# Kernel opening reworked: PE warm-up matmuls, first RMS norm summed in two parts, small constants loaded on the sync queue, and a new order of the first modulation steps

A Trainium2 kernel in Tile, reviewed for correctness before it was run.

## The reference

~~~python
import jax
import jax.numpy as jnp
from jax import lax
import numpy as np
D_MODEL = 1024
BATCH = 1
SEQ = 512
DEPTH = 2
GRID_W = 64
CTX_LEN = 256
HEAD_DIM = 64
ROPE_BASE = 10000.0
EPS = 1e-6
NEG_INF = -1e30
Q_BLOCK = 128
MLA_HEADS = 8
MLA_NOPE = 64
MLA_ROPE = 32
MLA_V = 64
MLA_Q_RANK = 256
MLA_KV_RANK = 128
MLA_IN = MLA_Q_RANK + MLA_KV_RANK + MLA_ROPE
NA_HEADS = 8
NA_KR_MAX = 8
NA_KC = 16
NA_CB = 16
NA_KB = 2 * NA_KC
SWA_HEADS = 16
SWA_KV_HEADS = 2
SWA_WINDOW = 128
SWA_BLOCK = 128
D_FF = (-(-8 * D_MODEL // 3) + 255) // 256 * 256
EVEN_IN = MLA_IN + 3 * NA_HEADS * HEAD_DIM
EVEN_OUT = MLA_HEADS * MLA_V + NA_HEADS * HEAD_DIM
ODD_IN = (SWA_HEADS + 2 * SWA_KV_HEADS) * HEAD_DIM
ODD_OUT = SWA_HEADS * HEAD_DIM
N_EVEN = (DEPTH + 1) // 2
N_ODD = DEPTH // 2
kernel_name = 'hybrid_mla_natten_swa_dit'
def rms_norm(x, gain=None):
    xf = x.astype(jnp.float32)
    y = xf * lax.rsqrt(jnp.mean(xf * xf, axis=-1, keepdims=True) + EPS)
    if gain is not None:
        y = y * gain.astype(jnp.float32)
    return y.astype(x.dtype)
def modulate(x, shift, scale):
    return rms_norm(x) * (1 + scale) + shift
def axial_rope(x, rows, cols):
    half = x.shape[-1] // 2
    inv = ROPE_BASE ** (-jnp.arange(0, half, 2, dtype=jnp.float32) / half)
    def rot(xa, pos):
        ang = pos.astype(jnp.float32)[:, None] * inv
        cos = jnp.cos(ang)[None, :, None, :]
        sin = jnp.sin(ang)[None, :, None, :]
        x1, x2 = jnp.split(xa.astype(jnp.float32), 2, axis=-1)
        return jnp.concatenate([x1 * cos - x2 * sin, x1 * sin + x2 * cos], axis=-1)
    xr, xc = jnp.split(x, 2, axis=-1)
    return jnp.concatenate([rot(xr, rows), rot(xc, cols)], axis=-1).astype(x.dtype)
def swiglu(h, w_gate_up, w_down):
    g, u = jnp.split(h @ w_gate_up, 2, axis=-1)
    return (jax.nn.silu(g) * u) @ w_down
def mla_heads(p_lat, p_ctx, rows, cols, q_norm, kv_norm, w_q_up, w_uk, w_uv, ctx_out):
    b, s = p_lat.shape[:2]
    n_ctx = p_ctx.shape[1]
    scale = (MLA_NOPE + MLA_ROPE) ** -0.5
    def queries(p, rotate):
        q = rms_norm(p[..., :MLA_Q_RANK], q_norm) @ w_q_up
        q = q.reshape(p.shape[0], p.shape[1], MLA_HEADS, MLA_NOPE + MLA_ROPE)
        q_nope, q_rope = q[..., :MLA_NOPE], q[..., MLA_NOPE:]
        if rotate:
            q_rope = axial_rope(q_rope, rows, cols)
        return jnp.einsum('bshn,hcn->bshc', q_nope, w_uk), q_rope
    def keys(p, rotate):
        c_kv = rms_norm(p[..., MLA_Q_RANK:MLA_Q_RANK + MLA_KV_RANK], kv_norm)
        k_rope = p[..., MLA_Q_RANK + MLA_KV_RANK:][:, :, None, :]
        if rotate:
            k_rope = axial_rope(k_rope, rows, cols)
        return c_kv, k_rope[:, :, 0]
    def attend(q_lat, q_rope, c_kv, k_rope):
        sc = jnp.einsum('bqhc,bkc->bhqk', q_lat, c_kv) + jnp.einsum('bqhr,bkr->bhqk', q_rope, k_rope)
        p = jax.nn.softmax(sc.astype(jnp.float32) * scale, axis=-1).astype(c_kv.dtype)
        return jnp.einsum('bhqk,bkc->bqhc', p, c_kv)
    ckv_c, kr_c = keys(p_ctx, False)
    ckv_l, kr_l = keys(p_lat, True)
    ckv_all = jnp.concatenate([ckv_c, ckv_l], axis=1)
    kr_all = jnp.concatenate([kr_c, kr_l], axis=1)
    ql, qr = queries(p_lat, True)
    nb = s // Q_BLOCK
    def to_blocks(t):
        return t.reshape(b, nb, Q_BLOCK, *t.shape[2:]).swapaxes(0, 1)
    o = lax.map(lambda a: attend(a[0], a[1], ckv_all, kr_all), (to_blocks(ql), to_blocks(qr)))
    o = o.swapaxes(0, 1).reshape(b, s, MLA_HEADS, MLA_KV_RANK)
    o_lat = jnp.einsum('bshc,hcv->bshv', o, w_uv).reshape(b, s, MLA_HEADS * MLA_V)
    o_ctx = None
    if ctx_out:
        qlc, qrc = queries(p_ctx, False)
        oc = attend(qlc, qrc, ckv_c, kr_c)
        o_ctx = jnp.einsum('bshc,hcv->bshv', oc, w_uv).reshape(b, n_ctx, MLA_HEADS * MLA_V)
    return o_lat, o_ctx
def na_heads(q, k, v, qc, kc, vc, rel_bias, ctx_out):
    b, s, h, d = q.shape
    n_ctx = kc.shape[1]
    n_rows = s // GRID_W
    kr = min(NA_KR_MAX, n_rows)
    n_cb = GRID_W // NA_CB
    scale = d ** -0.5
    qcol = np.arange(GRID_W).reshape(n_cb, NA_CB)
    q_start = np.clip(qcol - NA_KC // 2, 0, GRID_W - NA_KC)
    kb_start = np.clip(np.arange(n_cb) * NA_CB - NA_KC // 2, 0, GRID_W - NA_KB)
    kcol = kb_start[:, None] + np.arange(NA_KB)
    col_ok = (kcol[:, None, :] >= q_start[..., None]) & (kcol[:, None, :] < q_start[..., None] + NA_KC)
    dc_idx = np.clip(kcol[:, None, :] - qcol[..., None] + NA_KC - 1, 0, 2 * NA_KC - 2)
    col_bias = rel_bias[:, :, dc_idx].astype(jnp.float32)
    kg = k.reshape(b, n_rows, GRID_W, h, d)
    vg = v.reshape(b, n_rows, GRID_W, h, d)
    q_rows = q.reshape(b, n_rows, n_cb, NA_CB, h, d).swapaxes(0, 1)
    def row(args):
        r, qr = args
        rs = jnp.clip(r - kr // 2, 0, n_rows - kr)
        k_blk = lax.dynamic_slice_in_dim(kg, rs, kr, axis=1)[:, :, kcol]
        v_blk = lax.dynamic_slice_in_dim(vg, rs, kr, axis=1)[:, :, kcol]
        s_lat = jnp.einsum('bnqhd,bknmhd->bhnqkm', qr, k_blk).astype(jnp.float32) * scale
        dr_idx = rs + jnp.arange(kr) - r + NA_KR_MAX - 1
        s_lat = s_lat + col_bias[:, dr_idx].transpose(0, 2, 3, 1, 4)[None]
        s_lat = jnp.where(col_ok[:, :, None, :], s_lat, NEG_INF).reshape(b, h, n_cb, NA_CB, kr * NA_KB)
        s_ctx = jnp.einsum('bnqhd,bchd->bhnqc', qr, kc).astype(jnp.float32) * scale
        p = jax.nn.softmax(jnp.concatenate([s_ctx, s_lat], axis=-1), axis=-1).astype(v.dtype)
        p_lat = p[..., n_ctx:].reshape(b, h, n_cb, NA_CB, kr, NA_KB)
        return (jnp.einsum('bhnqc,bchd->bnqhd', p[..., :n_ctx], vc)
                + jnp.einsum('bhnqkm,bknmhd->bnqhd', p_lat, v_blk))
    o = lax.map(row, (jnp.arange(n_rows), q_rows))
    o_lat = o.swapaxes(0, 1).reshape(b, s, h * d)
    o_ctx = None
    if ctx_out:
        sc = jnp.einsum('bqhd,bkhd->bhqk', qc, kc).astype(jnp.float32) * scale
        pc = jax.nn.softmax(sc, axis=-1).astype(vc.dtype)
        o_ctx = jnp.einsum('bhqk,bkhd->bqhd', pc, vc).reshape(b, n_ctx, h * d)
    return o_lat, o_ctx
def swa_heads(q, k, v, qc, kc, vc, sinks, ctx_out):
    b, s, h, d = q.shape
    kvh = k.shape[2]
    g = h // kvh
    n_ctx = kc.shape[1]
    scale = d ** -0.5
    nb = s // SWA_BLOCK
    n_side = -(-SWA_WINDOW // SWA_BLOCK)
    pad = n_side * SWA_BLOCK
    kw = (2 * n_side + 1) * SWA_BLOCK
    def windows(t):
        tp = jnp.pad(t, ((0, 0), (pad, pad), (0, 0), (0, 0))).reshape(b, nb + 2 * n_side, SWA_BLOCK, kvh, d)
        return jnp.concatenate([tp[:, j:j + nb] for j in range(2 * n_side + 1)], axis=2).swapaxes(0, 1)
    q_pos = jnp.arange(s).reshape(nb, SWA_BLOCK)
    k_pos = (jnp.arange(nb)[:, None] - n_side) * SWA_BLOCK + jnp.arange(kw)[None, :]
    sink_col = sinks.astype(jnp.float32).reshape(kvh, g, 1, 1)
    def attend(qb, kb, vb, band_ok):
        tq = qb.shape[1]
        qg = qb.reshape(b, tq, kvh, g, d)
        s_ctx = jnp.einsum('bqkgd,bckd->bkgqc', qg, kc).astype(jnp.float32) * scale
        parts = [jnp.broadcast_to(sink_col, (b, kvh, g, tq, 1)), s_ctx]
        if kb is not None:
            s_lat = jnp.einsum('bqkgd,bmkd->bkgqm', qg, kb).astype(jnp.float32) * scale
            parts.append(jnp.where(band_ok, s_lat, NEG_INF))
        p = jax.nn.softmax(jnp.concatenate(parts, axis=-1), axis=-1).astype(vc.dtype)
        o = jnp.einsum('bkgqc,bckd->bqkgd', p[..., 1:1 + n_ctx], vc)
        if kb is not None:
            o = o + jnp.einsum('bkgqm,bmkd->bqkgd', p[..., 1 + n_ctx:], vb)
        return o.reshape(b, tq, h * d)
    def block(args):
        qb, kb, vb, qp, kp = args
        ok = (jnp.abs(kp[None, :] - qp[:, None]) <= SWA_WINDOW) & (kp >= 0)[None, :] & (kp < s)[None, :]
        return attend(qb, kb, vb, ok)
    q_blocks = q.reshape(b, nb, SWA_BLOCK, h, d).swapaxes(0, 1)
    o = lax.map(block, (q_blocks, windows(k), windows(v), q_pos, k_pos))
    o_lat = o.swapaxes(0, 1).reshape(b, s, h * d)
    o_ctx = attend(qc, None, None, None) if ctx_out else None
    return o_lat, o_ctx
def even_mixer(a_lat, a_ctx, rows, cols, w_in, q_norm, kv_norm, w_q_up, w_uk, w_uv, rel_bias, w_out, ctx_out):
    b, s, _ = a_lat.shape
    n_ctx = a_ctx.shape[1]
    p_lat = a_lat @ w_in
    p_ctx = a_ctx @ w_in
    o_mla_lat, o_mla_ctx = mla_heads(p_lat[..., :MLA_IN], p_ctx[..., :MLA_IN], rows, cols,
                                     q_norm, kv_norm, w_q_up, w_uk, w_uv, ctx_out)
    na_l = p_lat[..., MLA_IN:].reshape(b, s, 3, NA_HEADS, HEAD_DIM)
    na_c = p_ctx[..., MLA_IN:].reshape(b, n_ctx, 3, NA_HEADS, HEAD_DIM)
    o_na_lat, o_na_ctx = na_heads(na_l[:, :, 0], na_l[:, :, 1], na_l[:, :, 2],
                                  na_c[:, :, 0], na_c[:, :, 1], na_c[:, :, 2], rel_bias, ctx_out)
    o_lat = jnp.concatenate([o_mla_lat, o_na_lat], axis=-1) @ w_out
    o_ctx = jnp.concatenate([o_mla_ctx, o_na_ctx], axis=-1) @ w_out if ctx_out else None
    return o_lat, o_ctx
def odd_mixer(a_lat, a_ctx, rows, cols, w_in, sinks, w_out, ctx_out):
    b, s, _ = a_lat.shape
    n_ctx = a_ctx.shape[1]
    def split(p, t):
        q = p[..., :SWA_HEADS * HEAD_DIM].reshape(b, t, SWA_HEADS, HEAD_DIM)
        kv = p[..., SWA_HEADS * HEAD_DIM:].reshape(b, t, 2, SWA_KV_HEADS, HEAD_DIM)
        return q, kv[:, :, 0], kv[:, :, 1]
    q, k, v = split(a_lat @ w_in, s)
    q = axial_rope(q, rows, cols)
    k = axial_rope(k, rows, cols)
    qc, kc, vc = split(a_ctx @ w_in, n_ctx)
    o_lat, o_ctx = swa_heads(q, k, v, qc, kc, vc, sinks, ctx_out)
    return o_lat @ w_out, (o_ctx @ w_out if ctx_out else None)
def setup_inputs(seed: int = 0) -> dict:
    key = jax.random.key(seed)
    ks = jax.random.split(key, 20)
    nrm = jax.random.normal
    f32 = jnp.float32
    return {
        'x': nrm(ks[0], (BATCH, SEQ, D_MODEL), f32),
        'c': nrm(ks[1], (BATCH, D_MODEL), f32),
        'ctx': nrm(ks[2], (BATCH, CTX_LEN, D_MODEL), f32),
        'c_ctx': nrm(ks[3], (D_MODEL,), f32),
        'mod_w': nrm(ks[4], (DEPTH, D_MODEL, 6 * D_MODEL), f32) * (0.5 * D_MODEL ** -0.5),
        'mod_b': nrm(ks[5], (DEPTH, 6 * D_MODEL), f32) * 0.02,
        'even_w_in': nrm(ks[6], (N_EVEN, D_MODEL, EVEN_IN), f32) * D_MODEL ** -0.5,
        'mla_q_norm': 1.0 + 0.02 * nrm(ks[7], (N_EVEN, MLA_Q_RANK), f32),
        'mla_kv_norm': 1.0 + 0.02 * nrm(ks[8], (N_EVEN, MLA_KV_RANK), f32),
        'mla_w_q_up': nrm(ks[9], (N_EVEN, MLA_Q_RANK, MLA_HEADS * (MLA_NOPE + MLA_ROPE)), f32) * MLA_Q_RANK ** -0.5,
        'mla_w_uk': nrm(ks[10], (N_EVEN, MLA_HEADS, MLA_KV_RANK, MLA_NOPE), f32) * MLA_NOPE ** -0.5,
        'mla_w_uv': nrm(ks[11], (N_EVEN, MLA_HEADS, MLA_KV_RANK, MLA_V), f32) * MLA_KV_RANK ** -0.5,
        'na_rel_bias': 0.2 * nrm(ks[12], (N_EVEN, NA_HEADS, 2 * NA_KR_MAX - 1, 2 * NA_KC - 1), f32),
        'even_w_out': nrm(ks[13], (N_EVEN, EVEN_OUT, D_MODEL), f32) * EVEN_OUT ** -0.5,
        'odd_w_in': nrm(ks[14], (N_ODD, D_MODEL, ODD_IN), f32) * D_MODEL ** -0.5,
        'swa_sinks': nrm(ks[15], (N_ODD, SWA_HEADS), f32),
        'odd_w_out': nrm(ks[16], (N_ODD, ODD_OUT, D_MODEL), f32) * ODD_OUT ** -0.5,
        'ffn_w_gate_up': nrm(ks[17], (DEPTH, D_MODEL, 2 * D_FF), f32) * D_MODEL ** -0.5,
        'ffn_w_down': nrm(ks[18], (DEPTH, D_FF, D_MODEL), f32) * D_FF ** -0.5,
        'final_norm': 1.0 + 0.02 * nrm(ks[19], (D_MODEL,), f32),
    }
def reference(x, c, ctx, c_ctx, mod_w, mod_b, even_w_in, mla_q_norm, mla_kv_norm, mla_w_q_up, mla_w_uk,
              mla_w_uv, na_rel_bias, even_w_out, odd_w_in, swa_sinks, odd_w_out, ffn_w_gate_up, ffn_w_down,
              final_norm):
    s = x.shape[1]
    t = jnp.arange(s, dtype=jnp.int32)
    rows, cols = t // GRID_W, t % GRID_W
    h_lat, h_ctx = x, ctx
    silu_c = jax.nn.silu(c)[:, None, :]
    silu_cc = jax.nn.silu(c_ctx)[None, None, :]
    for l in range(DEPTH):
        ctx_out = l < DEPTH - 1
        sh_a, sc_a, g_a, sh_f, sc_f, g_f = jnp.split(silu_c @ mod_w[l] + mod_b[l], 6, axis=-1)
        csh_a, csc_a, cg_a, csh_f, csc_f, cg_f = jnp.split(silu_cc @ mod_w[l] + mod_b[l], 6, axis=-1)
        a_lat = modulate(h_lat, sh_a, sc_a)
        a_ctx = modulate(h_ctx, csh_a, csc_a)
        if l % 2 == 0:
            e = l // 2
            o_lat, o_ctx = even_mixer(a_lat, a_ctx, rows, cols, even_w_in[e], mla_q_norm[e], mla_kv_norm[e],
                                      mla_w_q_up[e], mla_w_uk[e], mla_w_uv[e], na_rel_bias[e], even_w_out[e],
                                      ctx_out)
        else:
            o = l // 2
            o_lat, o_ctx = odd_mixer(a_lat, a_ctx, rows, cols, odd_w_in[o], swa_sinks[o], odd_w_out[o], ctx_out)
        h_lat = h_lat + g_a * o_lat
        h_lat = h_lat + g_f * swiglu(modulate(h_lat, sh_f, sc_f), ffn_w_gate_up[l], ffn_w_down[l])
        if ctx_out:
            h_ctx = h_ctx + cg_a * o_ctx
            h_ctx = h_ctx + cg_f * swiglu(modulate(h_ctx, csh_f, csc_f), ffn_w_gate_up[l], ffn_w_down[l])
    return rms_norm(h_lat, final_norm)
_drawn_inputs = setup_inputs
def setup_inputs(seed=0):
    import zlib
    import numpy as np
    out = dict(_drawn_inputs(seed))
    spreads = {}
    factors = {'mla_q_norm': 8.0,
     'mla_kv_norm': 8.0,
     'na_rel_bias': 8.0,
     'swa_sinks': 28.791,
     'final_norm': 8.108}
    for name, (base, spread) in spreads.items():
        noise = np.random.default_rng([zlib.crc32(name.encode()), seed]).standard_normal(out[name].shape)
        drawn = base * np.exp(spread * noise) if base else spread * noise
        out[name] = jnp.asarray(drawn.astype(out[name].dtype))
    for name, factor in factors.items():
        out[name] = (out[name] * factor).astype(out[name].dtype)
    return out
~~~

## The kernel before

This version passed the check below.

Parts that the change does not touch are left out, as marked.

~~~python
from collections import deque
from contextlib import ExitStack, contextmanager
import numpy as np
import concourse.bass as bass
from concourse import mybir
from concourse._compat import with_exitstack
F32 = mybir.dt.float32
F32R = mybir.dt.float32r
AF = mybir.ActivationFunctionType
ALU = mybir.AluOpType
P = 128
D = 1024
KT = D // P
NL = 512
NX = 256
NT = NL + NX
GW = 64
NBLK = 4
EPS = 1e-6
BIG = -1e30
NFF = 22
DIRECT = (2, 3)
FIRST_STEPS = (5, 10), (6, 12)
CHUNKS = ((0, 4), (4, 4), (8, 4), (12, 4), (16, 4), (20, 2)), ((0, 3), (3, 3), (6, 4), (10, 4), (14, 4), (18, 4))
MLA_SCALE = 96.0 ** -0.5
LOWEST = -3.0e38
LATS = slice(0, NL)
CTXS = slice(NL, NT)
HT = NT // 2
TOK1, TOK2 = slice(0, HT), slice(HT, NT)
BUFS = dict(b=24, part=4, st=12, wr=3, wh=3, wl=3, p=8, ph=4, pl=4, sm=10, nb=2)
SIZES = dict(b=3072, st=3072, p=3072, nb=3072, wr=4096, wh=4096, wl=4096, ph=2048, pl=2048, sm=96)
PBUFS = dict(s=3, t=2, o=1, d=2)
LAG = 1
EV = "dr"
QF = 0
LQ, EACH = 50, 0
NR = "nb"
PE_MODS = ((0, 1), (0, 0), (0, 5))
KEEP = 1
OUTQ = 1
E1, EF = 1, 1
ORDER = ("2", "n3", "m", "")
AFTER = "012k5r678"
PACE = (3, 3, 3, 3, 5, 5, 5, 6, 5, 5, 3, 2)
KC = (1, 1, 0)
VP = 0
PT = (("p", "p", "p", "wr"), ("p", "p", "p", "wr"), ("p",))
COPY = ("vva", "vvva", "vva")
L3 = 50
SCHED = dict(schedule_with_timeline_sim=True)
TURN = ("ttd", "ttd", "td")
LOWER = 150
LOE = {(0, 2, 0): None, (0, 2, 1): None, (0, 5, 0): None, (0, 5, 1): 1, (1, 2, 0): None, (1, 2, 1): None, (1, 5, 0): None, (1, 5, 1): None}
PATTERN = ("fbsfbsfbbsfs",) * 3
BG = (0, 0, 0, 0, 0)
LATE = ((0, 1, 3, 5, 7), ()), (0,) * 4 + (1, 2, 2, 2, 1, 2, 2, 2, 1, 2, 3, 2, 1, 2, 3, 2, 0, 0), ((2,), (2,)) + ((0, 2, 4, 6),) * 3
FIRST = 2000
SUMS = 5, 6
STEPS = ((2, 3, 4, 4), 5, 3)
HALVES = (slice(0, 256), slice(256, 512))
SWAP8 = [(i // 16) * 16 + (i % 16 + 8) % 16 for i in range(32)]
SWAP16 = [(i + 16) % 32 for i in range(32)]
HB = 8
NEAR = (((0, 0, 256), (256, NL, NX)), ((256, 128, 192), (448, 64, 64), (0, NL, NX)),
        ((256, 256, 192), (448, 192, 64), (0, NL, NX)), ((0, 256, 512),))
NEAR_TILES = ((0, 1, 4, 5), (4, 5, 1, 6), (4, 5, 2, 7), (2, 3, 4, 5))
def pieces(c):
    cut = [(slice(max(c.start, x.start), min(c.stop, x.stop)), v) for v, x in enumerate((LATS, CTXS))]
    return [(x, v) for x, v in cut if x.start < x.stop]
def span(n):
    return max(0, n - 1), min(NBLK, n + 2)
@with_exitstack
def hybrid_kernel(ctx: ExitStack, tc, I, out):
    nc = tc.nc
    sb = ctx.enter_context(tc.tile_pool(name="sb"))
    ps = ctx.enter_context(tc.tile_pool(name="ps", bufs=1, space=bass.MemoryType.PSUM))
    dr = ctx.enter_context(tc.tile_pool(name="dr", bufs=1, space=bass.MemoryType.DRAM))
    count = [0]
    def T(tag, shape, dt=F32):
        count[0] += 1
        if tag not in SIZES:
            return sb.tile(shape, dt, tag=tag, name=f"{tag}_{count[0]}", bufs=BUFS.get(tag, 1))
        n = int(np.prod(shape[1:]))
        t = sb.tile([P, SIZES[tag] // (2 if dt == mybir.dt.bfloat16 else 4)], dt, tag=tag, name=f"{tag}_{count[0]}",
                    bufs=BUFS[tag])[: shape[0], :n]
        if len(shape) == 3:
            t = t.rearrange("p (a b) -> p a b", a=shape[1])
        return t
    def B(dt=F32, tag="b"):
        return T(tag, [P, NT], dt)
    def PS(tag):
        count[0] += 1
        return ps.tile([P, 512], F32, tag=tag, name=f"ps{tag}_{count[0]}", bufs=PBUFS[tag])
    ring = [0]
    def PG():
        ring[0] += 1
        return PS("stsdtsd"[ring[0] % 7])
    V, S, G, PE = nc.vector, nc.scalar, nc.gpsimd, nc.tensor
    def dma(o, i, eng=None):
        return (eng or nc.sync).dma_start(f(o), f(i))
    def f(ap):
        return ap.bitcast(F32) if ap.dtype == F32R else ap
    silu, marks = [], {}
    def behind(ins, *before):
        for x in before:
            tc.add_manual_dep(ins.ins, x.ins.name, mybir.DependencyInfo(mybir.DependencyClass.NoSync,
                              mybir.DependencyReason.DATA), reason="products in one run")
        return ins
    def in_turn(*ins):
        for a, b in zip(ins, ins[1:]):
            behind(b, a)
    def const(name, shape, dt=F32, eng=None):
        t = T(name if dt is F32 else "nb", shape, F32)
        dma(t, I[name], eng)
        if dt is F32:
            return t
        r = T(name + "_r", shape, dt)
        marks["cast"] = behind(S.copy(r, t), *silu)
        return r
    cond_col, pick = T("cond_col", [P, KT, 32]), T("pick", [P, 2])
    dma(cond_col, I["cond_col"])
    cond = T("cond", [P, 2, D])
    X = [B() for _ in range(KT)]
    for k in range(KT):
        load = dma(X[k][:, LATS], I["xc"][k, :, LATS], (nc.sync, S)[k % 2])
    silu.append(behind(S.activation(cond_col, cond_col, AF.Silu), load))
    ident_r = const("ident", [P, P], F32R, G)
    ident_cast = marks["cast"]
    dma(pick, I["pick"], G)
    modb = const("modb", [P, 96], eng=G)
    def load_cond(v, load, use):
        behind(dma(cond[:, v, :], I["cond"][v].partition_broadcast(P)), load)
        behind(S.activation(cond[:, v, :], cond[:, v, :], AF.Silu), use)
    ident = f(ident_r)
    eps = T("eps", [P, 1])
    V.memset(eps, EPS)
    ones = T("ones", [P, P])
    V.memset(ones, 1.0)
    zeros = T("zeros", [P, 1])
    G.memset(zeros, 0.0)
    MOD, picks, started = {}, [], []
    dense = [True]
    def mods_pe(l, comp, get):
        one = float(comp in (1, 4))
        for v in range(2):
            MOD[l, comp, v] = T(f"mod{l}{comp}{v}", [P, 8])
        for c in range(4):
            o = get()
            for k in range(KT):
                if k % 2 == 0:
                    if comp == 5:
                        if k == 4:
                            two = T("rope0", [P, 2, 512])
                        w = two[:, k // 2 - 2] if k > 3 else T("nb", [P, 512])
                    else:
                        w = T("st", [P, 512]) if comp == 1 else T(("ph", "pl")[k // 2 % 2], [P, 512])
                    (G if comp == 5 else nc.sync).dma_start(w, I["mod_wp"][PE_MODS.index((l, comp)), c, k // 2])
                g = slice(32 * (k % 4), 32 * (k % 4) + 32)
                PE.matmul(o[g, :NX], cond_col[:, k], w[:, NX * (k % 2) : NX * (k % 2) + NX], start=k < 4, stop=k > 3)
            t, d = T("p", [P, NX]), get()
            S.copy(t, o[:, :NX])
            for m in range(2):
                behind(PE.matmul(d[:, 2 * m : 2 * m + 2], t[:, m * P : (m + 1) * P], pick, start=True, stop=True), *picks)
            for v in range(2):
                r = MOD[l, comp, v][:, 2 * c : 2 * c + 2]
                at = l * 48 + comp * 8 + 2 * c
                V.scalar_tensor_tensor(r, d[:, :4].rearrange("p (m x) -> p m x", x=2)[:, :, v], one,
                                       modb[:, at : at + 2], op0=ALU.add, op1=ALU.add)
                for m in range(2):
                    MOD[l, comp, v, 2 * c + m] = r[:, m : m + 1]
            yield
    def mod_tile(l, comp, m, vecs):
        at, one, ws = l * 48 + comp * 8 + m, float(comp in (1, 4)), []
        for i in range(2):
            ws.append(T(("ph", "pl")[i], [P, 512]))
            dma(ws[i], I["mod_w"][at, :, 512 * i : 512 * i + 512])
        for v in vecs:
            if m == 0:
                MOD[l, comp, v] = T(f"mod{l}{comp}{v}", [P, 8])
            t = MOD[l, comp, v]
            for i, w in enumerate(ws):
                behind(V.tensor_tensor_reduce(out=T("p", [P, 512], mybir.dt.bfloat16), in0=w, in1=cond[:, v, 512 * i : 512 * i + 512],
                                              op0=ALU.mult, op1=ALU.add, scale=1.0, scalar=t[:, m : m + 1] if i else 0.0,
                                              accum_out=t[:, m : m + 1]), *started)
            if m == KT - 1:
                V.scalar_tensor_tensor(t, t, one, modb[:, at - m : at + 1], op0=ALU.add, op1=ALU.add)
                for k in range(KT):
                    MOD[l, comp, v, k] = t[:, k : k + 1]
# ... lines 190 to 199 left out
    def late_mods():
# ... lines 201 to 206 left out
        for l, comp, m, vecs in units:
            w = fetch_unit(l, comp, m, vecs)
            yield True
            at, one = l * 48 + comp * 8 + m, float(comp in (1, 4))
            for v in vecs:
# ... lines 212 to 216 left out
                if m == KT - 1:
                    t = MOD[l, comp, v]
                    V.scalar_tensor_tensor(t, t, one, modb[:, at - m : at + 1], op0=ALU.add, op1=ALU.add)
                    for k in range(KT):
                        MOD[l, comp, v, k] = t[:, k : k + 1]
            yield False
    def late_step(place, fetch=True):
        marks["place"] = place
        if next(lates, True) is False and fetch:
            next(lates, None)
    mods, lates, gates = all_mods(), late_mods(), component(0, 5)
# ... lines 228 to 230 left out
    def mod(*which):
        while which not in MOD:
            bg()
        return MOD[which]
    def load_w(src, kt, m, eng=None, tag=None, after=()):
        r = T("wr", [P, kt * m])
        dma(r, src)
        h, lo = (B(F32R, tag)[:, : kt * m] if tag else T(x, [P, kt * m], F32R) for x in ("wh", "wl"))
        behind(S.copy(h, r), *after[:1])
        behind((G if eng else V).tensor_tensor(lo, r, f(h), op=ALU.subtract), *after[1:])
        return tuple(x.rearrange("p (k m) -> p k m", k=kt) for x in (h, lo))
    def mm3(outs, w, mov, first=True, last=True):
        wh, wl = w
        n = len(mov)
        begin = None
        for o, c in outs:
            for k, (mh, ml) in enumerate(mov):
                ins = PE.matmul(o, wh[:, k], mh[:, c], start=first and k == 0, stop=False)
                begin = begin or ins
                PE.matmul(o, wh[:, k], ml[:, c], start=False, stop=False)
                PE.matmul(o, wl[:, k], mh[:, c], start=False, stop=last and k == n - 1)
        return begin
    def banks(cols, get, rows=P):
# ... lines 254 to 257 left out
    def PO():
# ... lines 259 to 261 left out
        return outs[1][:, HALVES[outs[0] % 2]]
    def split(src, eng=None, dst=None):
        p, n = src.shape
        h, lo = dst or (B(F32R), B(F32R))
        marks["cast"] = S.copy(h[:p, :n], src)
        marks["split"] = (eng or V).tensor_tensor(lo[:p, :n], src, f(h[:p, :n]), op=ALU.subtract)
        return h, lo
    def spread(o, col):
        return PE.transpose(o, col, ident)
    def square_sum(acc, src, c, tag="p", eng=None):
        n = c.stop - c.start
        t = B(tag=tag)
        marks["square"] = S.activation(t[:, :n], src[:, c], AF.Square)
        if acc is None:
            return t
        marks["add"] = (eng or V).tensor_tensor(acc[:, :n], acc[:, :n], t[:, :n], op=ALU.add)
        return acc
    def rstd(acc, nfeat, c, r, get=PQ, tag="p", after=()):
        n, accs = c.stop - c.start, [x for x in acc if x is not None] if type(acc) is list else [acc]
        m, d = n // P, get()
        col = T("sm", [P, 6, 2]).rearrange("p a b -> p (a b)")[:, :m]
        for j, a in enumerate(accs):
            for i in range(m):
                x = PE.matmul(d[:, i : i + 1], a[:, i * P : (i + 1) * P], ones[:, :1], start=i + j == 0,
                              stop=j == len(accs) - 1, skip_group_check=True)
                marks["sum"] = behind(x, *([marks["sum"]] if i + j else after))
        marks["root"] = S.activation(col, d[:, :m], AF.Sqrt, bias=eps, scale=1.0 / nfeat)
        marks["diag"] = V.reciprocal(col, col)
        for i in range(0, n, 512):
            w = min(512, n - i)
# ... lines 292 to 295 left out
            if r is None:
                return d
            S.copy(r[:, c.start + i : c.start + i + w], d[:, :w])
    class Columns:
        def __init__(self, bank, start):
# ... lines 301 to 303 left out
    def rms(srcs, c, r, get=PQ, tag="p"):
        acc = None
        for s in srcs:
            acc = square_sum(acc, s, c, tag)
        rstd(acc, P * len(srcs), c, r, get, tag)
    def modulate(dst, src, k, r, l, comp, v, c, eng=None, after=()):
        t = B(tag="p")
        h, lo = dst
# ... lines 312 to 315 left out
    class Norm:
        def __init__(self, src, use, eng=None, order=range(KT), two=None):
            self.src, self.use, self.eng, self.acc, self.order, self.two, self.marks = src, use, eng, None, order, two, {}
            self.hold = ()
        def add(self, k, c):
# ... lines 321 to 324 left out
            else:
                self.acc = square_sum(self.acc if k else None, self.src[k], c, eng=self.eng if k < KT - 1 else None)
        def rest(self, acc, c, v):
            self.marks[c.start] = own = dict(marks)
            r = Columns(rstd(acc, D, c, None, PG, after=self.hold), c.start)
            own.update({x: marks[x] for x in ("sum", "root", "diag", "spread")})
            yield
            for k in self.order:
                self.use(k, r, c, v)
                yield
    def modulated(src, l, comp, eng=None, two=None):
        res, done = [], []
        def use(k, r, c, v):
# ... lines 338 to 340 left out
        return Norm(src, use, eng, two=two), res
    def rope(dst, src, tabs, swap, scale=1.0, tag="b", eng=None):
        p = src.shape[0]
        x, y = B(tag=tag), B(tag=tag)
# ... lines 345 to 360 left out
    turns, phase = [0], [0]
    def copy(dst, src):
        turns[1:] = [turns[1] + 1] if turns[1:] else [1]
        if COPY[phase[0]][turns[1] % len(COPY[phase[0]])] == "v":
# ... lines 365 to 426 left out
    def latent_lane(h, qs, blocks):
        sc = PS("s")
        for i, n in enumerate(qs):
            h.scores(sc[:, i * NX : (i + 1) * NX], n, CTXS)
        for i, n in enumerate(qs):
            a, z = h.reach(n)
            w = (z - a) * P
# ... lines 434 to 439 left out
            exps(p, slice(0, w + NX), h.mx(n), h.dn(n))
            for j, kt in enumerate([*range(a, z), 4, 5]):
                blocks[n, kt] = p[:, j * P : (j + 1) * P]
            yield True
    def near_lane(h, qs, blocks):
        for n in qs:
# ... lines 446 to 451 left out
            exps(p, slice(0, 512), h.mx(n), h.dn(n))
            for j, kt in enumerate(NEAR_TILES[n]):
                blocks[n, kt] = p[:, j * P : (j + 1) * P]
            yield True
    def context_lane(h, qs, blocks):
        sc, p = PS("s"), B(tag="p")
        for i, n in enumerate(qs):
            c = slice(i * NX, (i + 1) * NX)
            h.scores(sc[:, c], n, CTXS)
            take(p, c, sc[:, c], zeros.to_broadcast([P, NX]), -LOWEST, h.mx(n))
            exps(p, c, h.mx(n), h.dn(n))
            for j in range(2):
                blocks[n, 4 + j] = p[:, i * NX + j * P : i * NX + (j + 1) * P]
        yield True
    def job(lanes, use, then=None):
        all_blocks = [{} for _ in lanes]
# ... lines 468 to 475 left out
    def pair_jobs(hs, po, ctx_q, then):
        for qs in (((4, 5),) if ctx_q else ()) + ((0, 1), (2, 3)):
            c = slice(qs[0] * P, qs[0] * P + NX)
            yield job([(h, qs) for h in hs], lambda o, c=c: S.copy(po[:, c], o), then if qs[0] == 2 else None)
    def head_jobs(h, po, then):
        r = slice(64 * h.side, 64 * h.side + 64)
        for qs in ((4,), (5,)), ((0, 1), (2, 3)):
            def use(o, qs=qs):
                for i, x in enumerate(qs):
                    c = slice(x[0] * P, (x[-1] + 1) * P)
                    S.copy(po[r, c], o[64 * i : 64 * i + 64, : c.stop - c.start])
            yield job([(h, x) for x in qs], use, then if qs[0][0] == 0 else None)
    @contextmanager
# ... lines 489 to 506 left out
    def attend(jobs, lag=LAG):
        todo = deque()
        outs[1] = PS("o") if PBUFS["o"] == 1 else None
        for j in jobs:
            n, units = rate[0]
            bg(int(len_jobs[0] * units) - int((len_jobs[0] - 1) * units))
            len_jobs[0] += 1
            pattern = PATTERN[phase[0]]
            sides, back, front = pattern.count("s"), todo.popleft() if len(todo) >= lag else None, True
            i = 0
            for x in pattern:
# ... lines 518 to 535 left out
    def new_k(tag="st"):
        return [(B(F32R, tag), B(F32R, tag)) for _ in range(2)]
    def put_q(ts, scale, hi=None, lo=None, after=()):
        def use(src, c):
            for side, t in enumerate(ts):
                r, x = slice(64 * side, 64 * side + 64), slice(64 - 64 * side, 128 - 64 * side)
                if scale is None:
                    behind((hi or S.copy)(t[r, c], src[r]), *after)
                    (lo or G.tensor_tensor)(t[x, c], src[r], f(t[r, c]), op=ALU.subtract)
                    continue
                S.activation(t[r, c], src[r], AF.Copy, scale=scale)
                V.scalar_tensor_tensor(t[x, c], src[r], scale, f(t[r, c]), op0=ALU.mult, op1=ALU.subtract)
        return use
    def put_k(ks, copies=True, hi=None):
        def use(src, c):
            for side, (k1, k2) in enumerate(ks):
                r, x = slice(64 * side, 64 * side + 64), slice(64 - 64 * side, 128 - 64 * side)
                (hi or S.copy)(k1[r, c], src[r])
                V.tensor_tensor(k2[r, c], src[r], f(k1[r, c]), op=ALU.subtract)
                if copies:
                    dma(k1[x, c], k1[r, c], G if dense[0] else None)
                    dma(k2[x, c], k2[r, c], G if dense[0] else None)
                else:
                    S.copy(k1[x, c], src[r])
                    V.tensor_tensor(k2[x, c], src[r], f(k1[r, c]), op=ALU.subtract)
        return use
# ... lines 562 to 565 left out
    def stacked_scores(t1, ks):
        def scores(o, q, keys):
            x = t1[:, q * P : (q + 1) * P]
            PE.matmul(o, x, ks[0][:, keys], start=True, stop=False)
            PE.matmul(o, x, ks[1][:, keys], start=False, stop=True)
        return scores
    r = B(tag="nb")
    A = [(B(F32R), B(F32R)) for _ in range(KT)]
    def three(o, a, b, first, last):
        ins = PE.matmul(o, a[0], b[0], start=first, stop=False)
        PE.matmul(o, a[0], b[1], start=False, stop=False)
        return ins, PE.matmul(o, a[1], b[0], start=False, stop=last)
    def project(src, use, cols=(LATS, CTXS), m=P, every=2, eng=None, w=None, get=PQ):
        w = w or load_w(src, KT, m, eng)
        for c in cols:
            o, _ = banks([c], get, m)[0]
            for k in range(KT):
                mm3([(o, c)], (w[0][:, k : k + 1], w[1][:, k : k + 1]), A[k : k + 1], k == 0, k == KT - 1)
                if k % every == every - 1:
                    yield
            use(o, c)
    def put_vs(vs, kt, o):
        return [copy(vs[p][:, kt * P : (kt + 1) * P], o[:, p * P : (p + 1) * P]) for p in range(4)]
    def keys_of(v, side, mixed=None):
        def get(kt):
            t, i = (v, kt) if kt < 6 else (mixed, kt - 6)
            return t[:, i * P + 64 * side : i * P + 64 * side + 64]
        return get
    ov = [PS(x) for x in "ssstdd"]
    turn = [0]
    def PM():
        turn[0] += 1
        return PS("ot"[turn[0] % 2])
    tip = []
    def run(first, last):
        behind(first, *tip)
        tip[:] = [last]
    def first_norm(acc, c):
        n, d = (c.stop - c.start) // P, PM()
        col = T("sm", [P, 6, 2]).rearrange("p a b -> p (a b)")[:, :n]
        ins = [PE.matmul(d[:, i : i + 1], acc[:, i * P : (i + 1) * P], ones[:, :1], start=True, stop=True) for i in range(n)]
        run(ins[0], ins[-1])
        root = S.activation(col, d[:, :n], AF.Sqrt, bias=eps, scale=1.0 / D)
        V.reciprocal(col, col)
        return root, col
    def norm_spread(col, c):
        d = PM()[:, : c.stop - c.start]
        ins = [spread(d[:, i * P : (i + 1) * P], col[:, i : i + 1].to_broadcast([P, P])) for i in range((c.stop - c.start) // P)]
        run(ins[0], ins[-1])
        S.copy(r[:, c], d)
    fetched = []
    def fetch(o, i):
        fetched[:] = [behind(dma(o, i), *fetched)]
        return fetched[0]
    def chunk(comp, c):
        o, ins = PM(), []
        for k in range(KT):
            if k % 2 == 0:
                w = T("st", [P, 512]) if comp == 1 else T(("ph", "pl")[k // 2 % 2], [P, 512])
                fetch(w, I["mod_wp"][PE_MODS.index((0, comp)), c, k // 2])
            g = slice(32 * (k % 4), 32 * (k % 4) + 32)
            ins.append(PE.matmul(o[g, :NX], cond_col[:, k], w[:, NX * (k % 2) : NX * (k % 2) + NX], start=k < 4, stop=k > 3))
        run(ins[0], ins[-1])
        return o
    def chunk_put(comp, c, o):
        t, d = T("p", [P, NX]), PM()
        marks["sums"] = S.copy(t, o[:, :NX])
        ins = [PE.matmul(d[:, 2 * m : 2 * m + 2], t[:, m * P : (m + 1) * P], pick, start=True, stop=True) for m in range(2)]
        run(ins[0], ins[-1])
        for v in range(2):
            t = MOD[0, comp, v][:, 2 * c : 2 * c + 2]
            at = comp * 8 + 2 * c
            marks["mod"] = V.scalar_tensor_tensor(t, d[:, :4].rearrange("p (m x) -> p m x", x=2)[:, :, v], float(comp),
                                                  modb[:, at : at + 2], op0=ALU.add, op1=ALU.add)
            for m in range(2):
                MOD[0, comp, v, 2 * c + m] = t[:, m : m + 1]
    def load_start(k):
        w = T("wr", [P, 512])
        load = fetch(w, I["w_start"][k])
        if k < 6:
            t = T(("wh", "wl")[k % 2], [P, 1024], F32R)
            h, lo = t[:, :512], t[:, 512:]
        else:
            h, lo = (B(F32R, "st")[:, :512] for _ in range(2))
        marks["cast"] = S.copy(h, w)
        marks["split"] = V.tensor_tensor(lo, w, f(h), op=ALU.subtract)
        marks["start"] = load
        return h, lo
    def latent(k, between=None):
        for t in range(4):
            start_products(k, t)
            if t == 0 and between:
                between()
    lows = []
    def context(k):
        lows.append(modulate(A[k], X[k], k, r, 0, 0, 1, CTXS, after=lows[-2:-1]))
        for t in (4, 5):
            start_products(k, t)
    def start_products(k, t):
        run(*three(ov[t], [x[:, t * P : (t + 1) * P] for x in A[k]], starts[k], k == 0, k == KT - 1))
    for comp in (0, 1):
        for v in range(2):
            MOD[0, comp, v] = T(f"mod0{comp}{v}", [P, 8])
    acc = None
    for k in range(KT):
        acc = square_sum(acc, X[k], LATS)
        behind(marks["square"], *silu)
    behind(ident_cast, marks["square"])
    _, diag = first_norm(acc, LATS)
    scale = chunk(1, 0)
    norm_spread(diag, LATS)
    shift = chunk(0, 0)
    chunk_put(1, 0, scale)
    turns_of = [marks["sums"], marks["mod"]]
    chunk_put(0, 0, shift)
    turns_of += [marks["sums"], marks["mod"]]
    starts = []
    for c in range(4):
        if c == 0:
            starts, parts = [], []
            for k in range(2):
                starts.append(load_start(k))
                parts += [marks["cast"], marks["split"]]
        made = []
        for k in (2 * c, 2 * c + 1):
            used = modulate(A[k], X[k], k, r, 0, 0, 0, LATS)
            made += [marks["scaled"], marks["high"], used]
        s0, m0, s1, m1 = turns_of
        if c == 0:
            in_turn(s0, s1, parts[0], made[1], made[4], parts[2])
            in_turn(m0, made[0], m1, parts[1], made[3], made[2], made[5], parts[3])
        else:
            in_turn(s0, parts[0], s1, made[1], made[4], parts[2])
            in_turn(parts[1], m0, made[0], m1, made[3], made[2], made[5], parts[3])
        if c == 3:
            _, diag = first_norm(acc, CTXS)
        latent(2 * c)
        if c == 3:
            norm_spread(diag, CTXS)
        sums = [(comp, chunk(comp, c + 1)) for comp in ((1, 0) if c < 3 else ())]
        turns_of, parts = [], []
        for k in (2 * c + 2, 2 * c + 3) if c < 3 else ():
            starts.append(load_start(k))
            parts += [marks["cast"], marks["split"]]
        if c == 1:
            for k in range(KT):
                fetch(X[k][:, CTXS], I["xc"][k, :, CTXS])
        if c == 2:
            acc = None
            for k in range(KT):
                acc = square_sum(acc, X[k], CTXS)
                behind(marks["square"], used)
        def between():
            for comp, o in sums:
                chunk_put(comp, c + 1, o)
                turns_of.extend((marks["sums"], marks["mod"]))
        latent(2 * c + 1, between)
    for k in range(KT):
        context(k)
    for v in range(2):
        load_cond(v, marks["start"], marks["high"])
    VN = [B() for _ in range(4)]
    sets = [(new_q(), new_k()) for _ in range(2)]
    for t in range(6):
        started[:] = put_vs(VN, t, ov[t])
    def beside(gen):
        side_work.append(gen)
        return gen
    def nb_tiles(p):
        ts = {}
        for i in range(2):
            for s in range(2):
                ts[s, i] = B(tag=("nb", "b")[i])
                dma(ts[s, i], I["nb"][2 * p + s, i])
        cut = (slice(0, 512), slice(256, 768), slice(256, 768), slice(0, 512))
        return [lambda n, s=s: ts[s, n // 2][:, cut[n]] for s in range(2)]
    def put_rope(t, tabs, swap, rows=P, scale=1.0, tag="b", eng=None):
        def use(src, c):
            if c is LATS:
                rope(t[:rows, c], src, tabs, swap, scale, tag, eng)
            else:
                S.activation(t[:rows, c], src, AF.Copy, scale=scale)
        return use
    def gain(tiles, g0, col):
        for c in (LATS, CTXS):
            d, n = PQ(), c.stop - c.start
            for i in range(n // P):
                at = c.start // P + i
                spread(d[:, i * P : (i + 1) * P], col[:, at : at + 1].to_broadcast([P, P]))
            for j, t in enumerate(tiles):
                V.scalar_tensor_tensor(t[:, c], t[:, c], gains[:, g0 + j : g0 + j + 1], d[:, :n], op0=ALU.mult, op1=ALU.mult)
        return tiles
    roots = []
    def latent_roots():
        d, m = PG(), NT // P
        groups = (lat_raw[2:], lat_raw[:2])
        col = T("sm", [P, 6, 2]).rearrange("p a b -> p (a b)")[:, : m * len(groups)]
        for i, tiles in enumerate(groups):
            acc = None
            for t in tiles:
                s = B(tag="p")
                S.activation(s, t, AF.Square)
                if acc is not None:
                    G.tensor_tensor(s, s, acc, op=ALU.add)
                acc = s
            for j in range(m):
                PE.matmul(d[:, i * m + j : i * m + j + 1], acc[:, j * P : (j + 1) * P], ones[:, :1], start=True, stop=True)
        for i, tiles in enumerate(groups):
            c = slice(i * m, i * m + m)
            S.activation(col[:, c], d[:, c], AF.Sqrt, bias=eps, scale=1.0 / (P * len(tiles)))
            roots.append(col[:, c])
        V.reciprocal(col, col)
    def gained(groups):
        for i, (tiles, g0) in enumerate(groups):
            res = [split(t, V) for t in gain(tiles, g0, roots[i])]
            groups[i] = res
            yield
    rope0 = T("rope0", [P, 2, NL])
    behind(dma(rope0, I["rope0"]), marks["start"])
    gains = const("mla_gain", [P, 3])
    ON, lat_raw, kr = [], [None] * 3, []
    raws = []
    def projections():
# ... lines 789 to 791 left out
        for x in AFTER:
            if x in "012":
                lat_raw[int(x)] = B()
                yield from project(I["w_in0"][8 + int(x)], put(lat_raw[int(x)]), get=PG)
            elif x == "r":
                latent_roots()
# ... lines 798 to 800 left out
            else:
                raws.append(B(tag="p"))
                i = int(x) - 5
                yield from project(I["w_in0"][(2, 6, 3, 7)[i]], put(raws[i], scale=(0.125, 1.0)[i % 2]), get=PG)
    def split_pair(p):
# ... lines 806 to 809 left out
        t0, t1 = sets[p][0]
        S.copy(t0[:, :NT], q)
        lo = q.bitcast(F32R)
        V.tensor_tensor(lo, q, f(t0[:, :NT]), op=ALU.subtract)
        yield
        dma(t1[up, :NT], t0[dn, :NT])
        dma(t1[dn, :NT], lo[dn])
        dma(t0[dn, :NT], lo[up])
        (h0, l0), (h1, l1) = sets[p][1]
        S.copy(h0[:, :NT], k)
        V.tensor_tensor(l0[:, :NT], k, f(h0[:, :NT]), op=ALU.subtract)
        yield
        for x, y in ((h0, h1), (l0, l1)):
            dma(y[up, :NT], x[dn, :NT])
            dma(y[dn, :NT], x[dn, :NT])
            dma(x[dn, :NT], x[up, :NT])
        yield
    def finish(po, sums, nq):
# ... lines 828 to 831 left out
    def up(w, mov, use):
        for c in (LATS, CTXS):
            o = banks([c], PQ)
            mm3(o, w, mov)
# ... lines 836 to 839 left out
    ROPE, NOPE, USED = (slice(64, 96), slice(32, 64)), (slice(0, 64), slice(64, 128)), (slice(0, 96), slice(0, 128))
# ... lines 841 to 844 left out
    def mla_prepare():
# ... lines 846 to 851 left out
        for i in range(2):
            t = B()
            yield from up(cut(w, i * P, P), wu["cq"], put_rope(t, rope0, SWAP8, scale=MLA_SCALE, eng=V if "r" in EV and i == 0 else None))
            QR.append(split(t, V))
            if i == 0:
# ... lines 857 to 865 left out
    def values(p):
        VM.extend(B() for _ in range(2))
        wk = wu["kv"]
        for t in range(0, 6, 2):
            o = PQ()
            for i in range(2):
                tok = slice((t + i) * P, (t + i + 1) * P)
                three(o[:, i * NX : (i + 1) * NX], [x[:, tok] for x in wu["ckv"][0]],
                      [x[:, 1, p * P : p * P + NX] for x in wk], True, True)
            for j in range(2):
                copy(VM[p + j][:, t * P : (t + 2) * P].rearrange("p (t c) -> p t c", c=P),
                     o.rearrange("p (t j c) -> p t j c", t=2, j=2)[:, :, j])
            yield
    def latent_operands(h):
# ... lines 880 to 882 left out
        if p < 2:
# ... lines 884 to 888 left out
            if p == 0:
                for i in range(2):
                    dma(KA[s][i][ROPE[s]], KR[i][:32])
        (ka, kc), (qa, qb) = KA[s], QA[s][p % 2]
        for x, (hi, lo) in ((kn[p], (ka, kc)), (qn[p], (qa, qb))):
            S.copy(hi[r], x[r])
            (V if "l" in EV and p < 1 else G).tensor_tensor(lo[r], x[r], f(hi[r]), op=ALU.subtract)
        for t, x in zip((qa, qb), QR[h // 4]):
            if "d" in EV:
                dma(t[ROPE[s]], x[rr])
            else:
                G.dma_start(t[ROPE[s]], x[rr])
        def scores(o, q, keys):
            q = slice(q * P, (q + 1) * P)
            PE.matmul(o, qa[u, q], ka[u, keys], start=True, stop=False)
            PE.matmul(o, qb[u, q], ka[u, keys], start=False, stop=False)
            PE.matmul(o, qa[u, q], kc[u, keys], start=False, stop=True)
        return scores
    VX = []
# ... lines 908 to 948 left out
    OM, O = [], []
# ... lines 950 to 972 left out
    H = []
# ... lines 974 to 1041 left out
    home = [dr.tile([P, NT], F32, name=f"home{k}") for k in range(KT)]
    near_done, near_cast = [], []
    def combined(src, l, comp, c1, c2):
# ... lines 1045 to 1104 left out
        return Norm(src, use, G if l else None, (0, 4, 1, 5, 2, 6, 3, 7)), ops, sums
    def parts(t, h, lo, after=()):
        S.copy(h, t)
        marks["low"] = behind(V.tensor_tensor(lo, t, f(h), op=ALU.subtract), *after)
# ... lines 1109 to 1261 left out
    H = new
    parked = []
    for k in range(KT):
        t = dr.tile([P, NL], F32, name=f"parked{k}")
# ... lines 1266 to 1296 left out
    VS = B()
# ... lines 1298 to 1334 left out
    H = []
# ... lines 1336 to 1339 left out
    O = [split(o[:, LATS], dst=(B(F32R, "st"), B(F32R))) for o in OS]
# ... lines 1341 to 1347 left out
    def final1(src, hs):
        behind(S.activation(T("part", [P, 1]), eps, AF.Sqrt), marks["silu"])
        kept, first = [], []
        def root(sq, d):
            ins = []
            for a in sq:
# ... lines 1354 to 1408 left out
def _rope_table(pos, half, rep):
# ... lines 1410 to 1415 left out
    return np.ascontiguousarray(np.tile(np.concatenate(rows), (rep, 1, 1)).astype(np.float32))
def _arrange(a):
# ... lines 1418 to 1465 left out
    r["sink_bc"] = np.tile(s[None], (P, 1))
# ... lines 1467 to 1472 left out
_INS = ['x', 'c', 'ctx', 'c_ctx', 'mod_w', 'mod_b', 'even_w_in', 'mla_q_norm', 'mla_kv_norm', 'mla_w_q_up',
        'mla_w_uk', 'mla_w_uv', 'na_rel_bias', 'even_w_out', 'odd_w_in', 'swa_sinks', 'odd_w_out',
        'ffn_w_gate_up', 'ffn_w_down', 'final_norm']
_OUTS = [((1, 512, 1024), 'float32')]
def kernel(**inputs):
# ... lines 1478 to 1484 left out
    for name, a in _arrange({n: _np.asarray(inputs[n]) for n in _INS}).items():
        arrays[f"in_{name}_dram"] = a
        args[name] = nc.dram_tensor(f"in_{name}_dram", a.shape, _mybir.dt.from_np(a.dtype), kind="ExternalInput").ap()
    out = nc.dram_tensor("out_0_dram", (KT, P, NL), F32, kind="ExternalOutput").ap()
# ... lines 1489 to 1494 left out
~~~

## The change

The opening should keep TensorE's clock up and shorten the path to the first projection. Filler matmuls on `ones` run while the inputs load. The first norm's sum of squares is split so that the last two feature tiles do not wait for one long chain of adds. `ident`, `pick` and `modb` move from the GpSimd queue to the sync queue, with `pick` and `modb` issued after the first modulation weights. The scale half of the modulation is finished before the shift half starts, and the neighbourhood bias loads wait behind the start weights.

~~~diff
--- before.py
+++ after.py
@@ -117,27 +117,29 @@
             return t
         r = T(name + "_r", shape, dt)
         marks["cast"] = behind(S.copy(r, t), *silu)
         return r
+    eps = T("eps", [P, 1])
+    V.memset(eps, EPS)
+    ones = T("ones", [P, P])
+    V.memset(ones, 1.0)
     cond_col, pick = T("cond_col", [P, KT, 32]), T("pick", [P, 2])
     dma(cond_col, I["cond_col"])
     cond = T("cond", [P, 2, D])
     X = [B() for _ in range(KT)]
     for k in range(KT):
         load = dma(X[k][:, LATS], I["xc"][k, :, LATS], (nc.sync, S)[k % 2])
     silu.append(behind(S.activation(cond_col, cond_col, AF.Silu), load))
-    ident_r = const("ident", [P, P], F32R, G)
+    ident_r = const("ident", [P, P], F32R)
     ident_cast = marks["cast"]
-    dma(pick, I["pick"], G)
-    modb = const("modb", [P, 96], eng=G)
+    small = []
+    def small_loads():
+        dma(pick, I["pick"])
+        small.append(const("modb", [P, 96]))
     def load_cond(v, load, use):
         behind(dma(cond[:, v, :], I["cond"][v].partition_broadcast(P)), load)
         behind(S.activation(cond[:, v, :], cond[:, v, :], AF.Silu), use)
     ident = f(ident_r)
-    eps = T("eps", [P, 1])
-    V.memset(eps, EPS)
-    ones = T("ones", [P, P])
-    V.memset(ones, 1.0)
     zeros = T("zeros", [P, 1])
     G.memset(zeros, 0.0)
     MOD, picks, started = {}, [], []
     dense = [True]
@@ -599,21 +601,26 @@
     tip = []
     def run(first, last):
         behind(first, *tip)
         tip[:] = [last]
-    def first_norm(acc, c):
+    def first_norm(acc, c, fill=0):
         n, d = (c.stop - c.start) // P, PM()
         col = T("sm", [P, 6, 2]).rearrange("p a b -> p (a b)")[:, :n]
-        ins = [PE.matmul(d[:, i : i + 1], acc[:, i * P : (i + 1) * P], ones[:, :1], start=True, stop=True) for i in range(n)]
-        run(ins[0], ins[-1])
+        for j, a in enumerate(acc):
+            if j:
+                warm(fill)
+            for i in range(n):
+                x = PE.matmul(d[:, i : i + 1], a[:, i * P : (i + 1) * P], ones[:, :1], start=i + j == 0,
+                              stop=j == len(acc) - 1, skip_group_check=True)
+                run(x, x)
         root = S.activation(col, d[:, :n], AF.Sqrt, bias=eps, scale=1.0 / D)
         V.reciprocal(col, col)
-        return root, col
+        return col, root
     def norm_spread(col, c):
         d = PM()[:, : c.stop - c.start]
         ins = [spread(d[:, i * P : (i + 1) * P], col[:, i : i + 1].to_broadcast([P, P])) for i in range((c.stop - c.start) // P)]
         run(ins[0], ins[-1])
-        S.copy(r[:, c], d)
+        return S.copy(r[:, c], d)
     fetched = []
     def fetch(o, i):
         fetched[:] = [behind(dma(o, i), *fetched)]
         return fetched[0]
@@ -665,21 +672,32 @@
         run(*three(ov[t], [x[:, t * P : (t + 1) * P] for x in A[k]], starts[k], k == 0, k == KT - 1))
     for comp in (0, 1):
         for v in range(2):
             MOD[0, comp, v] = T(f"mod0{comp}{v}", [P, 8])
-    acc = None
+    def warm(n):
+        ins = [PE.matmul(ov[5][:, :P], ones, ones, start=True, stop=True) for _ in range(n)]
+        if ins:
+            run(ins[0], ins[-1])
+    warm(44)
+    accs = [None] * 2
     for k in range(KT):
-        acc = square_sum(acc, X[k], LATS)
+        i = int(k > 5)
+        accs[i] = square_sum(accs[i], X[k], LATS)
         behind(marks["square"], *silu)
     behind(ident_cast, marks["square"])
-    _, diag = first_norm(acc, LATS)
+    diag, root = first_norm(accs, LATS, 0)
     scale = chunk(1, 0)
-    norm_spread(diag, LATS)
-    shift = chunk(0, 0)
+    small_loads()
+    modb = small[0]
+    spread_copy = norm_spread(diag, LATS)
+    warm(1)
     chunk_put(1, 0, scale)
     turns_of = [marks["sums"], marks["mod"]]
+    shift = chunk(0, 0)
+    warm(2)
     chunk_put(0, 0, shift)
     turns_of += [marks["sums"], marks["mod"]]
+    warm(5)
     starts = []
     for c in range(4):
         if c == 0:
             starts, parts = [], []
@@ -691,15 +709,15 @@
             used = modulate(A[k], X[k], k, r, 0, 0, 0, LATS)
             made += [marks["scaled"], marks["high"], used]
         s0, m0, s1, m1 = turns_of
         if c == 0:
-            in_turn(s0, s1, parts[0], made[1], made[4], parts[2])
-            in_turn(m0, made[0], m1, parts[1], made[3], made[2], made[5], parts[3])
+            in_turn(s0, spread_copy, parts[0], s1, made[1], made[4], parts[2])
+            in_turn(m0, made[0], parts[1], m1, made[3], made[2], made[5], parts[3])
         else:
             in_turn(s0, parts[0], s1, made[1], made[4], parts[2])
             in_turn(parts[1], m0, made[0], m1, made[3], made[2], made[5], parts[3])
         if c == 3:
-            _, diag = first_norm(acc, CTXS)
+            diag, _ = first_norm([acc], CTXS)
         latent(2 * c)
         if c == 3:
             norm_spread(diag, CTXS)
         sums = [(comp, chunk(comp, c + 1)) for comp in ((1, 0) if c < 3 else ())]
@@ -735,9 +753,9 @@
         ts = {}
         for i in range(2):
             for s in range(2):
                 ts[s, i] = B(tag=("nb", "b")[i])
-                dma(ts[s, i], I["nb"][2 * p + s, i])
+                behind(dma(ts[s, i], I["nb"][2 * p + s, i]), marks["start"])
         cut = (slice(0, 512), slice(256, 768), slice(256, 768), slice(0, 512))
         return [lambda n, s=s: ts[s, n // 2][:, cut[n]] for s in range(2)]
     def put_rope(t, tabs, swap, rows=P, scale=1.0, tag="b", eng=None):
         def use(src, c):
~~~

## The check

The check is the build for the chip, then a run in the instruction-level simulator with its race detector on. The run must end, and the outputs must be finite and agree with the reference within bounds. The ways it can end:

A. it passes
B. a data race: two accesses to the same memory (SBUF, PSUM or DRAM) that nothing orders, a PSUM bank conflict among them
C. a semaphore race: a wait that different increments can meet, or an increment or clear that is not ordered with a wait and can change what the wait sees
D. deadlock or hang: instructions wait on each other for ever, whether the build finds the cycle, the simulator stops, or the run times out
E. NaN or inf turns up in an output or on the way
F. wrong values: finite, but they differ from the reference by more than the check allows
G. a read of memory that was never written or still holds another tile's data, or an access out of bounds
H. the build refuses the kernel: no space, an operand or instruction that the hardware rules do not allow, or a check of the builder such as low-precision accumulation
I. the chip stops the program with an error

## The review, before the run

**Warm-up bank.** This place deserves the least trust. `warm` writes `ov[5][:, :P]`, a "d" tile, long before `start_products(0, 5)`.
- Tag "d" has two buffers. No other "d" tile is written before `ov[4]` and `ov[5]`, so `ov[5]` merely takes its slot first.
- Every filler uses `start=True, stop=True`, and all of them run before the first `latent`. No group in that bank is open.
- Nothing reads the filler result. The real group begins with `start=first` at `k == 0`; it clears the bank's written-bits and overwrites the 128s. Both writers are on PE, ordered by the write-after-write dependency and by `tip`.
- `ones` is now memset before `warm(44)`, so no unwritten bytes are read.

**Split norm sums.** `start=i + j == 0` is set only on the first column of the first part.
- As the Trainium skill's PSUM page says, a start clears the bits of the whole bank. Columns 1..3 of part 0 therefore overwrite and part 1 adds.
- This needs program order, and `run(x, x)` chains each matmul. `rstd` already uses the same flags with `skip_group_check=True`.
- `accs[0]` holds k=0..5 and `accs[1]` holds k=6,7, so each square is counted once.
- `first_norm([acc], CTXS)` has two columns in one part: the first starts, the second overwrites. `acc` is set at `c == 2`, before its use at `c == 3`.
- Both call sites unpack the new return order `col, root`.
- `warm(0)` returns an empty list and skips `run`.

**PSUM slots through `PM`.** The opening still takes six turns, so later parity is unchanged.
- Now t: norm; o: scale chunk; t: spread; o: scale put; t: shift chunk; o: shift put.
- "o" has one buffer. The scale put's matmul already needs `s0`, the last reader of the scale chunk. The shift put waits for the scale STTs ending in `m0`, which depend on nothing later.
- "t" has two buffers. The shift chunk takes the norm's slot after `root`, and `ov[3]` takes the spread's slot after `spread_copy`.

**Order edges, cycle hunt.**
- ACT: `s0, spread_copy, parts[0], s1, high0, high1, parts[2]`.
- DVE: `m0, scaled0, parts[1], m1, scaled1, used0, used1, parts[3]`.
- PE: sums, scale chunk, spread, scale put, shift chunk, shift put, `latent(0)`.
- `s1` now waits for the first weight cast, whose DMA follows the chunk loads in the `fetch` chain. Those loads find free `st`, `ph` and `pl` slots, and the cast needs no PE result.
- `m1` needs `s1`, and `parts[1]` needs `parts[0]`. Every edge points forward.

**Slots of tag "p".** The eight squares fill all eight buffers. The put copies reuse squares already added. `s1` first-writes its tile before `scaled0` does in code order, and `s1` does not depend on `scaled0`, so slot order closes no cycle.

**Late constants.** `small_loads()` and `modb = small[0]` come before the first `chunk_put`, the first user of both `pick` and `modb`. The other users of `modb` are closures and generators that have not run yet. `ident` still has its own "nb" tile, and its cast still precedes the transposes by data.

**Bias loads.** `behind(dma(...), marks["start"])` points at the eighth start-weight load, issued earlier on the same sync queue. That load depends on no bias tile, so the edge only delays.

**Shapes and space.** The filler is fp32 [128,128] × [128,128] into 128 columns, within one bank. No tag, size or buffer count changed, so SBUF and the eight PSUM banks stay as they were.

**Numerics.** Only the association of one fp32 sum changes.

Chances: A 93%, B 1%, C 1%, D 2%, E 0.5%, F 1%, G 0.5%, H 1%, I 0%.

Forecast: A

## The result

The version passed the check. It also gave the right result on a Trainium2 chip.

## Why

Nothing was run with a part left out. The passing check and the correct chip run show that the version holds, and the reasons below come from the code.

**Two-part norm sum.** The old code made each column its own group with `start=True, stop=True`, so nothing accumulated. Now each of the four columns gets two matmuls: the part with k=0..5, then the part with k=6,7.

The flag is `start=i + j == 0`, so only column 0 of part 0 starts. The Trainium skill's PSUM page says a start clears the written-bits of the whole bank in the written quadrants. After that one start, columns 1..3 of part 0 find clear bits and overwrite. All four columns of part 1 find set bits and add. `run(x, x)` keeps this order on PE.

A small slip would be `start=j == 0`. The starts of columns 1, 2 and 3 would clear the bit of the columns before them. Part 1 would then overwrite columns 0..2, and only column 3 would hold the full sum. Three of the four latent token tiles would be normalised from two of eight feature tiles, giving finite, wrong values (not run).

**Fillers in `ov[5]`.** `warm` writes `ov[5][:, :P]` with `start=True, stop=True`. Every call stands before the loop over `c`, and the bank's real group first opens in `context(0)`, where `start_products` passes `k == 0` as the start. That start overwrites what the fillers left, and `tip` orders the two on PE. A filler placed between `context(0)` and `context(7)` would clear the bits and overwrite 128 columns of an open sum (not run).

**The single "o" bank.** In code order the "o" tiles of the opening are the scale chunk, the scale put and the shift put.
- The scale put needs the scale chunk's bank, which is free after `s0`. Its matmul reads the output of that same copy anyway.
- The shift put needs the scale put's bank, which is free after the two adds ending in `m0`.

The DVE chain `in_turn(m0, made[0], parts[1], m1, made[3], ...)` puts `m0` first, so the bank is freed. The slip would be `m1` ahead of `m0`. The scale put comes first in code and holds the bank until `m0`. The shift put comes second and waits for that bank, while `m0` would wait for `m1`, which needs the shift put's matmul. That is a cycle (not run).

**The "t" banks.** Their order is norm, spread, shift chunk, then `ov[3]`. The two slots are freed by the norm's root activation and by `spread_copy`. Neither depends on a later "t" tile.

**ACT order.** `s0, spread_copy, parts[0], s1` makes the shift copy wait for the first start-weight cast. By data that cast needs only its DMA and its slots. The steps ahead of it in the chain, `s0` and `spread_copy`, wait for PE work, but only for work issued before the shift chunk.

**Late constants.** `small_loads()` and `modb = small[0]` stand before the first `chunk_put`, which reads `pick` in a matmul and `modb` in the add. Had the loads come after it, `modb` would have been unbound in Python and `pick` unwritten.

**Bias loads.** `marks["start"]` is last set, in the lines shown, by `load_start(7)`. That load needs no bias tile, so the edge can only delay.

**What stays open.** The evidence does not show how much each ordering edge contributes, nor whether the fillers save time. Part of the body of `modulate` and parts of the later phases are left out, so their side of these dependencies is known only through the pass.

## On a chip

A simulator pass alone leaves open what bits and data earlier kernels left in physical PSUM. The Trainium skill's PSUM page says both persist, and the code opens the norm bank and the `ov` banks with a start flag, so it does not inherit them. The chip run gave the right result; nothing shown measures whether the fillers raise the PE clock.

## The review in hindsight

The forecast was right. The deciding step was the split sum: "Columns 1..3 of part 0 therefore overwrite and part 1 adds." It applied the bank-wide clear to each column and then found the order in `run(x, x)`. The count of "o" and "t" turns and the walk through the three engine chains closed the deadlock question: the count named the last reader that frees each bank, and the walk found every edge pointing forward.

Three phrases are loose; none of them changes the forecast. "the cast needs no PE result" holds for its data alone, since `s0` and `spread_copy` stand ahead of it in the ACT chain. "`ones` is now memset before `warm(44)`" is true but suggests that moving the memset makes the read safe. At its old place the memset already stood well ahead of `warm(44)` in the code, so the move changes only how early it is traced. The third is the bound given for the fillers: it is the first `latent`, while `latent` touches `ov[0]` to `ov[3]`. The bound that matters is `context(0)`.

## What to carry to other kernels

When a sum in PSUM is cut into parts that share a bank across several columns, check that in each bank and 32-partition quadrant the first matmul of the sum starts and no other does until the sum is complete, and that something keeps all the others behind that first one. When filler matmuls write a bank that a real group will use, find the call that opens that group and confirm that it opens with a start, that every filler comes before it, and that something orders the two. When steps are reordered over a one-buffer tag, list its tiles in code order of their first writes, name all the accessors of each, and check that no added edge puts one of them behind work of the next tile.
